# A change to a kernel

A Trainium2 kernel in Tile for eight cores. Each change is traced through the code before it is run; then its result is given, and at the end why.

## The inputs

From the reference program:

~~~python
D_MODEL = 2048
BATCH = 1
SEQ = 256
DEPTH = 1
GRID_W = 64
NA_HEAD_DIM = 64
NA_WIDTH = D_MODEL // 2
NA_HEADS = NA_WIDTH // NA_HEAD_DIM
NA_WIN_ROWS = 8
NA_WIN_COLS = 16
HG_KEY_DIM = 128
HG_VAL_DIM = 128
HG_WIDTH = D_MODEL // 2
HG_HEADS = HG_WIDTH // HG_VAL_DIM
HG_KEY_WIDTH = HG_HEADS * HG_KEY_DIM
HG_CHUNK = 64
N_BRANCHES = 2
NORM_EPS = 1e-6
IN_COLS = 4 * NA_WIDTH + 3 * HG_KEY_WIDTH + 2 * HG_WIDTH + N_BRANCHES * D_MODEL
kernel_name = "hybrid_natten_hgrn2_gated_merge_encoder"
_drawn_inputs = setup_float32
def setup_float32(seed: int = 0) -> dict:
    key = jax.random.key(0)
    ks = jax.random.split(key, 11)
    f32 = jnp.float32
    nrm = lambda k, s: jax.random.normal(k, s, f32)
    x = nrm(ks[0], (BATCH, SEQ, D_MODEL))
    norm_pre_w = 1.0 + 0.02 * nrm(ks[1], (DEPTH, D_MODEL))
    w_in = nrm(ks[2], (DEPTH, D_MODEL, IN_COLS)) * D_MODEL ** -0.5
    b_gate = 0.02 * nrm(ks[3], (DEPTH, N_BRANCHES * D_MODEL))
    na_rel_bias = 0.1 * nrm(ks[4], (DEPTH, NA_HEADS, 2 * NA_WIN_ROWS - 1, 2 * NA_WIN_COLS - 1))
    hg_lb_logits = 0.5 * nrm(ks[5], (DEPTH + 1, 2, HG_KEY_WIDTH))
    hg_norm_w = 1.0 + 0.02 * nrm(ks[6], (DEPTH, HG_WIDTH))
    w_branch = nrm(ks[7], (DEPTH, NA_WIDTH + HG_WIDTH, D_MODEL)) * NA_WIDTH ** -0.5
    w_out = nrm(ks[8], (DEPTH, D_MODEL, D_MODEL)) * D_MODEL ** -0.5
    norm_post_w = 1.0 + 0.02 * nrm(ks[9], (DEPTH, D_MODEL))
    return {"x": x, "norm_pre_w": norm_pre_w, "w_in": w_in, "b_gate": b_gate,
            "na_rel_bias": na_rel_bias, "hg_lb_logits": hg_lb_logits, "hg_norm_w": hg_norm_w,
            "w_branch": w_branch, "w_out": w_out, "norm_post_w": norm_post_w}
def setup_float32(seed=0):
    import zlib
    import numpy as np
    out = dict(_drawn_inputs(seed))
    spreads = {}
    factors = {'b_gate': 8.0, 'na_rel_bias': 12.269, 'hg_norm_w': 11.446, 'norm_post_w': 11.275}
    for name, (base, spread) in spreads.items():
        noise = np.random.default_rng([zlib.crc32(name.encode()), seed]).standard_normal(out[name].shape)
        drawn = base * np.exp(spread * noise) if base else spread * noise
        out[name] = __import__('jax').numpy.asarray(drawn.astype(out[name].dtype))
    for name, factor in factors.items():
        out[name] = (out[name] * factor).astype(out[name].dtype)
    return out
def setup_inputs():
    return {k: jnp.asarray(v).astype(jnp.bfloat16) for k, v in setup_float32(0).items()}
~~~

## The kernel

This version passes the check below.

~~~python
from contextlib import ExitStack
import concourse.bass as bass
import concourse.tile as tile
from concourse import mybir
BF = mybir.dt.bfloat16
F32 = mybir.dt.float32
I8 = mybir.dt.int8
ACT = mybir.ActivationFunctionType
ALU = mybir.AluOpType
AX = mybir.AxisListType
GROUP = [list(range(8))]
ALL8 = ("core_a", "core_b", "hbm")
T = 256
D = 2048
KC = 16
EPS = 1e-6
CLAMP = -40.0
def input_shard_spec():
    return {
        "na_rel_bias": (None, ALL8, None, None),
        "hg_lb_logits": (None, None, ALL8),
        "hg_norm_w": (None, ALL8),
        "w_branch": (None, None, ALL8),
        "w_out": (None, None, ALL8),
        "norm_post_w": (None, ALL8),
    }
def kernel(tc, ins, outs):
    nc = tc.nc
    V, S, G, PE, SP = nc.vector, nc.scalar, nc.gpsimd, nc.tensor, nc.sync
    x, w_in = ins["x"], ins["w_in"]
    out = outs[0]
    PSUM = bass.MemoryType.PSUM
    with tc.tile_pool(name="sb", bufs=1) as sb, tc.tile_pool(name="wk", bufs=2) as wk, tc.tile_pool(
        name="ps", bufs=4, space=PSUM
    ) as ps, ExitStack() as sched:
        ptx = ExitStack()
        ptp = ptx.enter_context(tc.tile_pool(name="pt", bufs=1, space=PSUM))
        def bank(dt=F32):
            return ps.tile([128, 512 if dt == F32 else 1024], dt, name="bank", tag="bank")
        def gbank():
            return pgp.tile([128, 512], F32, name="gbank", tag="gbank")
        def lbank():
            return plp.tile([128, 512], F32, name="lbank", tag="lbank")
        sched.enter_context(tc.manual_schedule())
        epst = sb.tile([128, 1], F32, name="epst")
        G.memset(epst[:], EPS)
        one1 = sb.tile([128, 1], F32, name="one1")
        G.memset(one1[:], 1.0)
        def rsqrt(dst, src, scale):
            S.activation(out=dst, in_=src, func=ACT.Ln, scale=scale, bias=epst[:, 0:1])
            S.activation(out=dst, in_=dst, func=ACT.Exp, scale=-0.5)
        zz = sb.tile([128, 512], BF, name="zz")
        V.memset(zz[:], 0.0)
        S.preload_act_table_set("natural_log_exp_and_others")
        xs = [sb.tile([128, D], BF, name=f"xs{tt}") for tt in range(2)]
        for tt in range(2):
            SP.dma_start(out=xs[tt][:], in_=x[0, tt * 128 : (tt + 1) * 128, :])
        pid = SP.partition_id()
        vpid = V.partition_id()
        vec = sb.tile([KC + 5, 128], BF, name="vec")
        S.dma_start(out=vec[0:KC, :], in_=ins["norm_pre_w"][0, :].rearrange("(k p) -> k p", p=128))
        S.dma_start(out=vec[KC : KC + 4, :], in_=ins["hg_lb_logits"][:, :, :].rearrange("l d p -> (l d) p"))
        S.dma_start(out=vec[KC + 4 : KC + 5, :], in_=ins["hg_norm_w"][:, :])
        def split(name, n):
            return [sb.tile([128, KC // 2, n], BF, name=f"{name}{h}") for h in range(2)]
        def of(t):
            return lambda k: t[k // 8][:, k % 8, :]
        def load_cols(t, base, parts=(0, 1)):
            n = t[0].shape[2]
            for h in parts:
                SP.dma_start(
                    out=t[h][:],
                    in_=w_in[0, h * 1024 : (h + 1) * 1024, bass.ds(pid * n + base, n)].rearrange("(k p) c -> p k c", p=128),
                )
        def load_full(t, src, order=(0, 1)):
            for h in order:
                SP.dma_start(out=t[h][:], in_=src[0, h * 1024 : (h + 1) * 1024, :].rearrange("(k p) c -> p k c", p=128))
        def hold(*tiles):
            for t in tiles:
                G.memset(t[:, 0, 0:1], 0.0)
        def load_sec(w, base):
            for j in range(4):
                SP.dma_start(
                    out=w[j][:],
                    in_=w_in[0, bass.ds((pid % 2) * 1024, 1024), bass.ds((pid // 2) * 1024 + (base + j * 256), 256)].rearrange("(k p) c -> p k c", p=128),
                )
        (t_hz,) = (split(n, 128) for n in ("w_hz",))
        w_hg = [sb.tile([128, 8, 256], BF, name=f"w_hg{j}") for j in range(4)]
        w_na = [sb.tile([128, 8, 256], BF, name=f"w_na{j}") for j in range(4)]
        t_ga, t_gb = w_hg[0:2], w_hg[2:4]
        t_wb, t_wo = (split(n, 256) for n in ("wb", "wo"))
        w_hz, w_ga, w_gb, wb, wo = (of(t) for t in (t_hz, t_ga, t_gb, t_wb, t_wo))
        load_sec(w_hg, 4096)
        load_sec(w_na, 0)
        ident = sb.tile([128, 128], BF, name="ident")
        G.memset(ident[:], 1.0)
        G.affine_select(out=ident[:], in_=ident[:], pattern=[[-1, 128]], compare_op=ALU.is_equal, fill=0.0, base=0, channel_multiplier=1)
        scs = sb.tile([128, 8], F32, name="scs")
        G.memset(scs[:], 1.0)
        G.memset(scs[:, 0:2], 0.125)
        scl = sb.tile([128, 1], F32, name="scl")
        V.tensor_copy(scl[:], scs[:, bass.ds(vpid, 1)])
        oEa = [sb.tile([128, 8, 128], BF, name=f"oEa{tt}") for tt in range(2)]
        oEb = sb.tile([128, 8, T], BF, name="oEb")
        yE = [[sb.tile([128, 8, 128], BF, name=f"yE{tt}{c}") for c in range(2)] for tt in range(2)]
        zE = [[sb.tile([128, 8, 128], BF, name=f"zE{tt}{n}") for n in range(2)] for tt in range(2)]
        sE = [sb.tile([128, 8, 2], BF, name=f"sE{tt}") for tt in range(2)]
        ra = sb.tile([128, 8, T], BF, name="ra")
        rah = sb.tile([128, 8, T], BF, name="rah")
        bufs = oEa + [oEb] + yE[0] + yE[1] + zE[0] + zE[1] + sE + [ra, rah]
        cc = sched.enter_context(tc.collective(replica_groups=GROUP, shared_outs=[t[:] for t in bufs], sems=len(bufs)))
        used = []
        def gather(dst, src, **pat):
            sem = cc.sems[len(used)]
            used.append(sem)
            inc = cc.remote_dma_broadcast_einops(dst, src, remote_sem=sem, **(pat or {"repeat": "R p f -> S p R f"}))
            cc.wait_inc(sem, inc, acquire=[dst])
        ones = sb.tile([128, 128], BF, name="ones")
        G.memset(ones[:], 1.0)
        onef = sb.tile([128, 128], F32, name="onef")
        G.memset(onef[:], 1.0)
        z16 = sb.tile([128, 2, 2, T], BF, name="z16")
        G.memset(z16[:], 0.0)
        lf1 = sb.tile([128, 2, 32], F32, name="lf1")
        lf2 = sb.tile([128, 2, 32], F32, name="lf2")
        G.memset(lf1[:], 0.0)
        G.memset(lf2[:], 0.0)
        qz = sb.tile([128, 2, T], BF, name="qz")
        G.memset(qz[:], 0.0)
        mf = sb.tile([128, 2, 2, 16], I8, name="mf")
        mb = sb.tile([128, 2, 2, 16], I8, name="mb")
        for m_, sgn in ((mf, 1), (mb, -1)):
            G.memset(m_[:], 1)
            for b in range(4):
                blk = m_[32 * b : 32 * b + 32, :, :, :]
                G.affine_select(out=blk, in_=blk, pattern=[[0, 2], [16 * sgn, 2], [sgn, 16]], compare_op=ALU.is_ge, fill=0.0, base=0, channel_multiplier=-sgn)
                if sgn == 1:
                    G.affine_select(out=blk, in_=blk, pattern=[[0, 2], [-16, 2], [0, 16]], compare_op=ALU.is_ge, fill=0.0, base=0, channel_multiplier=1)
                else:
                    G.affine_select(out=blk, in_=blk, pattern=[[0, 2], [16, 2], [0, 16]], compare_op=ALU.is_ge, fill=0.0, base=15, channel_multiplier=-1)
        flip = sb.tile([128, 128], BF, name="flip")
        G.memset(flip[:], 0.0)
        for p0 in (0, 64):
            G.memset(flip[p0 : p0 + 64, p0 : p0 + 64], 1.0)
            G.affine_select(out=flip[p0 : p0 + 64, p0 : p0 + 64], in_=flip[p0 : p0 + 64, p0 : p0 + 64], pattern=[[1, 64]], compare_op=ALU.is_equal, fill=0.0, base=-63, channel_multiplier=1)
        mk = sb.tile([128, 6, 64], BF, name="mk")
        G.memset(mk[:], 0.0)
        for p0 in (0, 64):
            lo, hi = mk[p0 : p0 + 64, :, 0:48], mk[p0 : p0 + 64, :, 16:64]
            G.affine_select(out=lo, in_=lo, pattern=[[0, 6], [1, 48]], compare_op=ALU.is_ge, fill=-1e30, base=-55, channel_multiplier=1)
            G.affine_select(out=hi, in_=hi, pattern=[[0, 6], [-1, 48]], compare_op=ALU.is_ge, fill=-1e30, base=54, channel_multiplier=-1)
        xT = sb.tile([128, KC, T], BF, name="xT")
        ss = sb.tile([128, 2, 4], F32, name="ss")
        rs = sb.tile([128, 2], F32, name="rs")
        vecf = sb.tile([128, KC + 5], F32, name="vecf")
        npwf = vecf
        pwm = bank()
        for _ in range(6):
            PE.matmul(pwm[:], lhsT=zz[:, 0:128], rhs=zz[:], start=True, stop=True)
        V.memset(ss[:], 0.0)
        junk = [sb.tile([128, D], BF, name=f"junk{tt}") for tt in range(2)]
        def sumsq(tt, j, c0, c1, c2):
            S.activation(out=junk[tt][:, c0:c1], in_=xs[tt][:, c0:c1], func=ACT.Square, accum_out=ss[:, tt, j : j + 1])
            V.scalar_tensor_tensor(out=junk[tt][:, c1:c2], in0=xs[tt][:, c1:c2], scalar=1.0, in1=xs[tt][:, c1:c2], op0=ALU.mult, op1=ALU.mult, accum_out=ss[:, tt, j + 1 : j + 2])
        pnw = bank(BF)
        sumsq(0, 0, 0, 1024, D)
        sumsq(1, 0, 0, 640, 1152)
        pts = [ptp.tile([128, 4, T], BF, name=f"pt{b}") for b in range(4)]
        def xpose(tt, b):
            for kk in range(4):
                k = b * 4 + kk
                PE.transpose(pts[b][:, kk, tt * 128 : tt * 128 + 128], xs[tt][:, k * 128 : (k + 1) * 128], ident[:])
        def xevac_v(b):
            V.tensor_tensor(out=xT[:, b * 4 : b * 4 + 4, :], in0=pts[b][:], in1=vecf[:, b * 4 : b * 4 + 4].unsqueeze(2).to_broadcast([128, 4, T]), op=ALU.mult)
        def xevac_s(b):
            for kk in range(4):
                k = b * 4 + kk
                S.activation(out=xT[:, k, :], in_=pts[b][:, kk, :], func=ACT.Copy, scale=vecf[:, k : k + 1])
        xTh = sb.tile([128, 8, T], BF, name="xTh")
        def xhalf(b):
            V.tensor_copy(xTh[:, b * 4 : b * 4 + 4, :], xT[:, bass.ds((vpid % 2) * 8 + b * 4, 4), :])
        for b in (0, 2, 1, 3):
            xpose(0, b)
        PE.transpose(pnw[:, 0 : KC + 5], vec[:], ident[0 : KC + 5, 0 : KC + 5])
        V.tensor_copy(vecf[:], pnw[:, 0 : KC + 5])
        for b in (0, 2, 1, 3):
            xpose(1, b)
        dl = sb.tile([128, 2, 2], F32, name="dl")
        xevac_v(0)
        xevac_s(2)
        xhalf(0)
        xevac_v(1)
        xevac_s(3)
        xhalf(1)
        sumsq(1, 2, 1152, 1600, D)
        V.tensor_reduce(out=rs[:], in_=ss[:], axis=AX.X, op=ALU.add)
        rsqrt(rs[:], rs[:], 1.0 / D)
        dg = sb.tile([128, 2, 128], F32, name="dg")
        V.tensor_tensor(out=dl[:, 0, :], in0=vecf[:, KC + 2 : KC + 4], in1=vecf[:, KC : KC + 2], op=ALU.subtract)
        V.tensor_tensor(out=dl[:, 1, :], in0=vecf[:, KC : KC + 2], in1=vecf[:, KC + 2 : KC + 4], op=ALU.subtract)
        S.activation(out=dg[:, 0, :], in_=ident[:], func=ACT.Copy, scale=rs[:, 0:1])
        V.tensor_scalar(out=dg[:, 1, :], in0=ident[:], scalar1=rs[:, 1:2], scalar2=None, op0=ALU.mult)
        S.activation(out=dl[:], in_=dl[:], func=ACT.Exp)
        lb2 = sb.tile([128, 2, 2], F32, name="lb2")
        V.tensor_scalar(out=lb2[:], in0=dl[:], scalar1=1.0, scalar2=None, op0=ALU.add)
        V.reciprocal(out=lb2[:], in_=lb2[:])
        lnol = sb.tile([128, 2], F32, name="lnol")
        S.activation(out=lnol[:], in_=lb2[:, 1, :], func=ACT.Ln)
        rrow = sb.tile([128, T], F32, name="rrow")
        def times_rrow(dst, src, n):
            V.tensor_tensor(out=dst, in0=src, in1=bass.AP(tensor=rrow[:].tensor, offset=rrow[:].offset, ap=[list(rrow[:].ap[0]), [0, n], [1, T]]), op=ALU.mult)
        def rrow_mm():
            pr = bank()
            for tt in range(2):
                PE.matmul(pr[:, tt * 128 : tt * 128 + 128], lhsT=onef[:], rhs=dg[:, tt, :], start=True, stop=True)
            S.copy(rrow[:], pr[:, 0:T])
        def projT(dst, w, k0=0, k1=KC):
            for k in range(k0, k1):
                PE.matmul(dst, lhsT=w(k), rhs=xT[:, k, :], start=(k == 0), stop=(k == KC - 1))
        def sec_mm(w, j, rhs, p, ks):
            for k, dd in [(k, dd) for k in ks for dd in range(2)] if ks else [(k, dd) for dd in range(2) for k in range(8)]:
                first, last = (k == ks[0], k == ks[-1]) if ks else (k == 0, k == 7)
                PE.matmul(p[dd], lhsT=w[j][:, k, dd * 128 : dd * 128 + 128], rhs=rhs[:, k, :], start=first, stop=last)
        def two(split=False):
            p = bank()
            return [p[:, 0:T], bank()[:, 0:T] if split else p[:, T : 2 * T]]
        ph = sb.tile([128, 8, T], BF, name="ph")
        xTn = sb.tile([128, 8, T], BF, name="xTn")
        ptx.close()
        plp = sched.enter_context(tc.tile_pool(name="pl", bufs=2, space=PSUM))
        pgp = sched.enter_context(tc.tile_pool(name="pg", bufs=2, space=PSUM))
        for j in range(4):
            p = two(j == 0)
            sec_mm(w_hg, j, xTh, p, list(range(8)) if j == 0 else None)
            if j == 0:
                rrow_mm()
            for dd in range(2):
                times_rrow(ph[:, 2 * j + dd : 2 * j + dd + 1, :], p[dd].unsqueeze(1), 1)
            if j in (0, 1):
                times_rrow(xTn[:, 4 * j : 4 * j + 4, :], xTh[:, 4 * j : 4 * j + 4, :], 4)
        gather(rah[:], ph[:], rearrange="R p s f -> s p R f")
        hold(t_ga[0])
        load_cols(t_ga, 9216)
        NBW = 5 * 31 + 64
        nbx = sb.tile([128, 2, NBW], BF, name="nbx")
        nb = sb.tile([128, 2, 6, 64], BF, name="nb")
        for r in range(2):
            SP.dma_start(
                out=nbx[r * 64 : r * 64 + 64, :, :],
                in_=bass.AP(tensor=ins["na_rel_bias"], offset=(5 - r) * 31 - 48, ap=[[1, 64], [465, 2], [1, NBW]]),
            )
        bg = sb.tile([4, 128], BF, name="bg")
        for b in range(2):
            SP.dma_start(out=bg[2 * b : 2 * b + 2, :], in_=ins["b_gate"][0, bass.ds(pid * 256 + 2048 * b, 256)].rearrange("(c p) -> c p", p=128))
        load_cols(t_gb, 9216 + 2048, (0,))
        qk = sb.tile([128, 3, T], F32, name="qk")
        ZW = 264
        Z = sb.tile([128, 2, ZW], F32, name="Z")
        V.memset(Z[:, :, 0:1], 0.0)
        zt = Z[:]
        fst = [None, None]
        rahs = rah[:].rearrange("p (s m) t -> p s m t", m=2)
        def forget_a(d):
            fl = wk.tile([128, T], F32, name="fl")
            fst[d] = fl
            V.tensor_tensor(out=fl[:], in0=rahs[:, 1 + d, 0, :], in1=rahs[:, 1 + d, 1, :], op=ALU.add)
            V.tensor_scalar(out=fl[:], in0=fl[:], scalar1=CLAMP, scalar2=None, op0=ALU.max)
        def forget_b(d):
            fl = fst[d]
            e = wk.tile([128, T], F32, name="e")
            S.activation(out=e[:], in_=fl[:], func=ACT.Exp, scale=-1.0)
            l1 = wk.tile([128, T], F32, name="l1")
            S.activation(out=l1[:], in_=e[:], func=ACT.Ln, bias=one1[:, 0:1])
            l2 = wk.tile([128, T], F32, name="l2")
            S.activation(out=l2[:], in_=e[:], func=ACT.Ln, scale=lb2[:, 0, d : d + 1], bias=one1[:, 0:1])
            V.tensor_tensor_scan(out=Z[:, d, 1 : 1 + T], data0=l2[:], data1=l1[:], initial=0.0, op0=ALU.add, op1=ALU.subtract)
            G.tensor_tensor(out=fl[:], in0=fl[:], in1=l1[:], op=ALU.add)
            S.activation(out=qk[:, 2 * d, :], in_=fl[:], func=ACT.Exp, scale=-1.0, bias=lnol[:, d : d + 1])
        def zap(off, dims):
            return bass.AP(tensor=zt.tensor, offset=zt.offset + off, ap=[list(zt.ap[0])] + dims)
        def rel(dst, blk, ref):
            n = T // blk
            V.tensor_tensor(
                out=dst.rearrange("p d (n b) -> p d n b", b=blk),
                in0=zap(1, [[ZW - 1, 2], [blk, n], [1, blk]]),
                in1=zap(ref, [[ZW, 2], [blk, n], [0, blk]]),
                op=ALU.subtract)
        lvl, dvs = {}, {}
        def level_a(B):
            dv = sb.tile([128, 2, T], F32, name=f"dv{B}")
            dvs[B] = dv
            rel(dv[:], 2 * B, B)
            dvv = dv[:].rearrange("p d (n h b) -> p (d n) h b", h=2, b=B)
            S.activation(out=dvv[:, :, 0, :], in_=dvv[:, :, 0, :], func=ACT.Exp, scale=-1.0)
            S.activation(out=dvv[:, :, 1, :], in_=dvv[:, :, 1, :], func=ACT.Exp, scale=1.0)
        def level_b(B):
            dv5 = dvs[B][:].rearrange("p d (n h b) -> p d n h b", h=2, b=B)
            q5 = qk[:].rearrange("p d (n h b) -> p d n h b", h=2, b=B)
            if B > 16:
                L = sb.tile([128, 2, T], BF, name=f"L{B}")
                L5 = L[:].rearrange("p d (n h b) -> p d n h b", h=2, b=B)
                V.tensor_tensor(out=L5[:, :, :, 0, :], in0=dv5[:, :, :, 0, :], in1=q5[:, 0:2, :, 0, :], op=ALU.mult)
                G.tensor_tensor(out=L5[:, :, :, 1, :], in0=dv5[:, :, :, 1, :], in1=q5[:, 1:3, :, 1, :], op=ALU.mult)
                lvl[B] = L
            else:
                zv = z16[:].rearrange("p d w (n h b) -> p d w n h b", h=2, b=16)
                for d in range(2):
                    V.tensor_tensor(out=zv[:, d, d, :, 0, :], in0=dv5[:, d, :, 0, :], in1=q5[:, d, :, 0, :], op=ALU.mult)
                    G.tensor_tensor(out=zv[:, d, 1 - d, :, 1, :], in0=dv5[:, d, :, 1, :], in1=q5[:, d + 1, :, 1, :], op=ALU.mult)
        def level_mm(B):
            L = lvl[B]
            for n in range(T // (2 * B)):
                lo, mid, hi = n * 2 * B, n * 2 * B + B, (n + 1) * 2 * B
                for d in range(2):
                    s0, s1 = (lo, mid) if d == 0 else (mid, hi)
                    t0, t1 = (mid, hi) if d == 0 else (lo, mid)
                    PE.matmul(ppv[s0 % 128 : s0 % 128 + B, s0 // 128, t0:t1], lhsT=L[:, d, s0:s1], rhs=L[:, d, t0:t1], start=True, stop=True)
        pa = sb.tile([128, 8, T], BF, name="pa")
        def na_mm(j, engines):
            p = two(j == 3)
            sec_mm(w_na, j, xTn, p, None)
            for dd, e in enumerate(engines):
                if e == "s":
                    S.activation(out=pa[:, 2 * j + dd, :], in_=p[dd], func=ACT.Copy, scale=scl[:, 0:1])
                else:
                    V.tensor_scalar(out=pa[:, 2 * j + dd, :], in0=p[dd], scalar1=scl[:, 0:1], scalar2=None, op0=ALU.mult)
        def turn(dst, r4):
            for kt in range(2):
                for m in range(2):
                    PE.matmul(dst[:, kt * 128 : kt * 128 + 128], lhsT=r4[:, m, kt * 128 : kt * 128 + 128], rhs=ident[:], start=(m == 0), stop=(m == 1))
        gt = sb.tile([128, 2, 2, T], F32, name="gt")
        def gate_mm(pg, c, wg, h):
            for k in range(4 * h, 4 * h + 4):
                PE.matmul(pg[:, 0:T], lhsT=wg(k)[:, c * 128 : c * 128 + 128], rhs=xT[:, k, :], start=(k == 0), stop=(k == KC - 1))
        def gate_pre(b, c, pg):
            V.tensor_tensor(out=gt[:, b, c, :], in0=pg[:, 0:T], in1=rrow[:], op=ALU.mult)
        def gate_tanh(b, c):
            S.activation(out=gt[:, b, c, :], in_=gt[:, b, c, :], func=ACT.Tanh, scale=0.5, bias=bgf[:, 2 * b + c : 2 * b + c + 1])
        na_mm(0, "ss")
        for d in range(2):
            forget_a(d)
        na_mm(1, "vv")
        for d in range(2):
            forget_b(d)
        V.tensor_tensor(out=qk[:, 1, :], in0=rahs[:, 0, 0, :], in1=rahs[:, 0, 1, :], op=ALU.add)
        na_mm(2, "vs")
        level_a(128)
        level_a(64)
        na_mm(3, "sv")
        gather(ra[:], pa[:], rearrange="R p s f -> s p R f")
        hold(t_hz[0])
        load_cols(t_hz, 8192)
        load_cols(t_gb, 9216 + 2048, (1,))
        load_full(t_wb, ins["w_branch"])
        wpost = sb.tile([128, 256], BF, name="wpost")
        SP.dma_start(out=wpost[:], in_=bass.AP(tensor=ins["norm_post_w"], offset=0, ap=[[0, 128], [1, 256]]))
        hv = sb.tile([128, 2, 128], BF, name="hv")
        pv = lbank()
        pp = lbank()
        ppv = pp[:].rearrange("p (a t) -> p a t", t=T)
        turn(pv, rahs[:, 3, :, :])
        level_b(128)
        level_a(32)
        level_b(64)
        level_a(16)
        S.copy(hv[:].rearrange("p k d -> p (k d)"), pv[:, 0:T])
        dm = sb.tile([128, 2, T], F32, name="dm")
        rel(dm[:], 16, 8)
        V.tensor_scalar(out=dm[:], in0=dm[:], scalar1=-80.0, scalar2=80.0, op0=ALU.max, op1=ALU.min)
        ep = sb.tile([128, 2, T], F32, name="ep")
        en = sb.tile([128, 2, T], F32, name="en")
        S.activation(out=ep[:], in_=dm[:], func=ACT.Exp)
        S.activation(out=en[:], in_=dm[:], func=ACT.Exp, scale=-1.0)
        pga = [gbank(), gbank()]
        for c in range(2):
            for h in range(4):
                gate_mm(pga[c], c, w_ga, h)
        for B in (128, 64):
            level_mm(B)
        za = sb.tile([128, T], F32, name="za")
        zb = sb.tile([128, T], F32, name="zb")
        sga = sb.tile([128, T], F32, name="sga")
        sgb = sb.tile([128, T], F32, name="sgb")
        oTb = sb.tile([128, T], BF, name="oTb")
        ras = ra[:].rearrange("p (s m) t -> p s m t", m=2)
        kT = sb.tile([128, T], BF, name="kT")
        def qadd(h):
            hs = slice(h * 64, h * 64 + 64)
            V.tensor_tensor(out=qz[hs, h, :], in0=ras[hs, 0, 0, :], in1=ras[hs, 0, 1, :], op=ALU.add)
        def sigmoid_clamped(dst, z):
            S.activation(out=dst, in_=z, func=ACT.Exp, scale=-1.0)
            S.activation(out=dst, in_=dst, func=ACT.Ln, bias=one1[:, 0:1])
            S.activation(out=dst, in_=dst, func=ACT.Exp, scale=-1.0)
        qadd(0)
        V.tensor_tensor(out=kT[:], in0=ras[:, 1, 0, :], in1=ras[:, 1, 1, :], op=ALU.add)
        qadd(1)
        for h in range(2):
            G.tensor_tensor(
                out=nb[:, h, :, :], in0=bass.AP(tensor=nbx[:].tensor, offset=nbx[:].offset + h * NBW, ap=[list(nbx[:].ap[0]), [31, 6], [1, 64]]),
                in1=mk[:], op=ALU.add)
        level_b(32)
        level_b(16)
        lq = sb.tile([128, 2, T], BF, name="lq")
        lk = sb.tile([128, 2, T], BF, name="lk")
        V.tensor_tensor(out=lq[:, 0, :], in0=ep[:, 0, :], in1=qk[:, 1, :], op=ALU.mult)
        G.tensor_tensor(out=lk[:, 1, :], in0=ep[:, 1, :], in1=qk[:, 2, :], op=ALU.mult)
        V.tensor_tensor(out=lk[:, 0, :], in0=en[:, 0, :], in1=qk[:, 0, :], op=ALU.mult)
        V.tensor_tensor(out=lq[:, 1, :], in0=en[:, 1, :], in1=qk[:, 1, :], op=ALU.mult)
        G.tensor_tensor(out=za[:], in0=ras[:, 3, 0, :], in1=ras[:, 3, 1, :], op=ALU.add)
        G.tensor_scalar(out=za[:], in0=za[:], scalar1=CLAMP, scalar2=None, op0=ALU.max)
        sps, mxs, pes, sms = [], [], [], []
        for qt in range(2):
            sp = bank()
            spv = sp[:].rearrange("p (h t) -> p h t", t=T)
            sps.append(spv)
            for h in range(2):
                PE.matmul(spv[:, h, :], lhsT=qz[:, h, qt * 128 : qt * 128 + 128], rhs=kT[:], start=True, stop=False)
                PE.matmul(spv[:, h, :], lhsT=flip[:], rhs=nb[:, h, 2 - 2 * qt : 6 - 2 * qt, :].rearrange("p j c -> p (j c)"), start=False, stop=True)
            mx = wk.tile([128, 2], F32, name="mx")
            V.tensor_reduce(out=mx[:], in_=spv, axis=AX.X, op=ALU.max, negate=True)
            mxs.append(mx)
            pe = wk.tile([128, 2, T], BF, name="pe")
            sm = wk.tile([128, 2], F32, name="sm")
            pes.append(pe)
            sms.append(sm)
            for h in range(2):
                S.activation(out=pe[:, h, :], in_=spv[:, h, :], func=ACT.Exp, bias=mx[:, h : h + 1], accum_out=sm[:, h : h + 1])
        pw = bank()
        turn(pw, ras[:, 2, :, :])
        av = sb.tile([128, 2, 128], BF, name="av")
        V.tensor_copy(av[:], pw[:, 0:T].rearrange("p (k d) -> p k d", k=2))
        for c in range(2):
            gate_pre(0, c, pga[c])
        sigmoid_clamped(sga[:], za[:])
        pz = bank()
        projT(pz[:, 0:T], w_hz, 0, KC)
        pl = lbank()
        plv = pl[:, 0:128].rearrange("p (v a t) -> p v a t", v=2, a=2)
        level_mm(32)
        for a in range(2):
            for b in range(4):
                c0 = a * 128 + b * 32
                o = slice(b * 32, b * 32 + 32)
                for d in range(2):
                    PE.matmul(ppv[o, a, c0 : c0 + 32], lhsT=z16[:, d, 0, c0 : c0 + 32], rhs=z16[:, d, 1, c0 : c0 + 32], start=(d == 0), stop=(d == 1))
        for a in range(2):
            for b in range(4):
                c0 = a * 128 + b * 32
                o = slice(b * 32, b * 32 + 32)
                for d in range(2):
                    PE.matmul(plv[o, d, a, :], lhsT=lk[:, d, c0 : c0 + 32], rhs=lq[:, d, c0 : c0 + 32], start=True, stop=True)
        PTs = []
        for qt in range(2):
            V.reciprocal(out=sms[qt][:], in_=sms[qt][:])
            dq = wk.tile([128, 2, 128], BF, name="dq")
            for h in range(2):
                V.tensor_scalar(out=dq[:, h, :], in0=ident[:], scalar1=sms[qt][:, h : h + 1], scalar2=None, op0=ALU.mult)
            ptb = bank()
            pq_ = ptb[:].rearrange("p (h a t) -> p h a t", h=2, t=128)
            for h in range(2):
                for kt in range(2):
                    PE.matmul(pq_[:, h, kt, :], lhsT=pes[qt][:, h, kt * 128 : kt * 128 + 128], rhs=dq[:, h, :], start=True, stop=True)
            PTs.append((wk.tile([128, 2, 2, 128], BF, name="PT"), pq_))
        pT = sb.tile([128, 2, T], BF, name="pT")
        S.copy(pT[:, 0, :], ppv[:, 0, :])
        S.copy(pT[:, 1, :], ppv[:, 1, :])
        S.copy(PTs[0][0][:], PTs[0][1])
        S.copy(PTs[1][0][:], PTs[1][1])
        V.tensor_tensor(out=zb[:], in0=pz[:, 0:T], in1=rrow[:], op=ALU.mult)
        V.tensor_scalar(out=zb[:], in0=zb[:], scalar1=CLAMP, scalar2=None, op0=ALU.max)
        V.copy_predicated(lf1[:].rearrange("p a t -> p (a t)"), mf[:].rearrange("p a h t -> p (a h t)"), plv[:, 0, :, :].rearrange("p a t -> p (a t)"))
        V.copy_predicated(lf2[:].rearrange("p a t -> p (a t)"), mb[:].rearrange("p a h t -> p (a h t)"), plv[:, 1, :, :].rearrange("p a t -> p (a t)"))
        V.tensor_tensor(out=lf1[:], in0=lf1[:], in1=lf2[:], op=ALU.add)
        def diag(ap, b):
            return bass.AP(tensor=ap.tensor, offset=ap.offset + b * 32, ap=[list(ap.ap[0]), [T + 128, 2], [1, 32]])
        for b in range(4):
            o = slice(b * 32, b * 32 + 32)
            V.tensor_tensor(out=diag(pT[o, :, :], b), in0=diag(ppv[o, :, :], b), in1=lf1[o, :, :], op=ALU.add)
        G.tensor_tensor(out=za[:], in0=za[:], in1=sga[:], op=ALU.mult)
        pgb = [gbank(), gbank()]
        for h in (0, 1):
            gate_mm(pgb[0], 0, w_gb, h)
        oTa = [sb.tile([128, 128], BF, name=f"oTa{tt}") for tt in range(2)]
        for tt in range(2):
            ts = slice(tt * 128, tt * 128 + 128)
            poa = bank()
            for h in range(2):
                for kt in range(2):
                    PE.matmul(poa[:, h * 128 : (h + 1) * 128], lhsT=av[:, kt, :], rhs=PTs[tt][0][:, h, kt, :], start=(kt == 0), stop=(kt == 1))
            for h in range(2):
                hs = slice(h * 64, h * 64 + 64)
                V.tensor_tensor(out=oTa[tt][hs, :], in0=poa[hs, h * 128 : (h + 1) * 128], in1=za[hs, ts], op=ALU.mult)
            gather(oEa[tt][:], oTa[tt][:])
        hold(t_wo[0])
        load_full(t_wo, ins["w_out"], (0,))
        G.tensor_scalar(out=wpost[:], in0=wpost[:], scalar1=0.5, scalar2=None, op0=ALU.mult)
        po = bank()
        for st in range(2):
            PE.matmul(po[:, 0:T], lhsT=hv[:, st, :], rhs=pT[:, st, :], start=(st == 0), stop=(st == 1))
        osq = sb.tile([128, T], BF, name="osq")
        S.activation(out=osq[:], in_=po[:, 0:T], func=ACT.Square)
        ob = sb.tile([128, T], F32, name="ob")
        V.tensor_copy(ob[:], po[:, 0:T])
        sigmoid_clamped(sgb[:], zb[:])
        for h in (2, 3):
            gate_mm(pgb[0], 0, w_gb, h)
        pn = bank()
        PE.matmul(pn[:, 0:T], lhsT=ones[:], rhs=osq[:], start=True, stop=True)
        rb = sb.tile([128, T], F32, name="rb")
        rsqrt(rb[:], pn[:, 0:T], 1.0 / 128)
        bgf = sb.tile([128, 4], F32, name="bgf")
        pbg = bank(BF)
        PE.transpose(pbg[:, 0:4], bg[:], ident[0:4, 0:4])
        V.tensor_scalar(out=bgf[:], in0=pbg[:, 0:4], scalar1=0.5, scalar2=None, op0=ALU.mult)
        S.preload_act_table_set("exp_and_others")
        V.scalar_tensor_tensor(out=ob[:], in0=ob[:], scalar=vecf[:, KC + 4 : KC + 5], in1=zb[:], op0=ALU.mult, op1=ALU.mult)
        V.tensor_tensor(out=ob[:], in0=ob[:], in1=sgb[:], op=ALU.mult)
        V.tensor_tensor(out=oTb[:], in0=ob[:], in1=rb[:], op=ALU.mult)
        gather(oEb[:], oTb[:])
        hold(t_wo[1])
        load_full(t_wo, ins["w_out"], (1,))
        for h in range(4):
            gate_mm(pgb[1], 1, w_gb, h)
        for c in range(2):
            gate_tanh(0, c)
        for c in range(2):
            gate_pre(1, c, pgb[c])
            gate_tanh(1, c)
        S.preload_act_table_set("natural_log_exp_and_others")
        yT = [[sb.tile([128, 128], BF, name=f"yT{tt}{c}") for c in range(2)] for tt in range(2)]
        py = {}
        def y_mm(tt, c, b):
            if (tt, c) not in py:
                py[tt, c] = bank()[:, 0:256].rearrange("p (b t) -> p b t", b=2)
            ts = slice(tt * 128, tt * 128 + 128)
            for r in range(8):
                PE.matmul(py[tt, c][:, b, :], lhsT=wb(b * 8 + r)[:, c * 128 : c * 128 + 128], rhs=oEb[:, r, ts] if b else oEa[tt][:, r, :], start=(r == 0), stop=(r == 7))
        def y_out(tt, c):
            ts = slice(tt * 128, tt * 128 + 128)
            yg = wk.tile([128, 2, 128], F32, name="yg")
            V.scalar_tensor_tensor(out=yg[:], in0=gt[:, :, c, ts], scalar=1.0, in1=py[tt, c], op0=ALU.add, op1=ALU.mult)
            V.tensor_tensor(out=yT[tt][c][:], in0=yg[:, 0, :], in1=yg[:, 1, :], op=ALU.add)
            gather(yE[tt][c][:], yT[tt][c][:])
        y_mm(0, 0, 0)
        y_mm(0, 1, 0)
        y_mm(1, 0, 0)
        for c in range(2):
            y_mm(0, c, 1)
            y_out(0, c)
        y_mm(1, 1, 0)
        for c in range(2):
            y_mm(1, c, 1)
            y_out(1, c)
        px = [[gbank(), gbank()], [lbank(), lbank()]]
        for tt in range(2):
            for i in range(2):
                PE.matmul(px[tt][i][:], lhsT=ident[:], rhs=xs[tt][:, 1024 + i * 512 : 1536 + i * 512], start=True, stop=False)
        def rstd(tt):
            sst = wk.tile([128, 1], F32, name="sst")
            V.tensor_reduce(out=sst[:], in_=sE[tt][:, :, :], axis=AX.XY, op=ALU.add)
            rsqrt(sst[:], sst[:], 0.25 / D)
            return sst
        sst = [None, None]
        for tt in range(2):
            szb = wk.tile([128, 2], BF, name="szb")
            zm = [wk.tile([128, 128], BF, name=f"zm{n}") for n in range(2)]
            for n in range(2):
                pzz = bank()
                for c in range(2):
                    for r in range(8):
                        PE.matmul(pzz[:, 0:128], lhsT=yE[tt][c][:, r, :], rhs=wo(2 * r + c)[:, n * 128 : n * 128 + 128], start=(c == 0 and r == 0), stop=(c == 1 and r == 7))
                junk2 = wk.tile([128, 128], BF, name="junk2")
                if n == 0:
                    V.tensor_tensor(out=zm[n][:], in0=pzz[:, 0:128], in1=wpost[:, n * 128 : n * 128 + 128], op=ALU.mult)
                    gather(zE[tt][0][:], zm[0][:])
                with nc.allow_low_precision(reason="each of the 16 partial sums is rounded once"):
                    S.activation(out=junk2[:], in_=pzz[:, 0:128], func=ACT.Square, accum_out=szb[:, n : n + 1])
                if n == 1:
                    gather(sE[tt][:], szb[:])
                    V.tensor_tensor(out=zm[n][:], in0=pzz[:, 0:128], in1=wpost[:, n * 128 : n * 128 + 128], op=ALU.mult)
                    gather(zE[tt][1][:], zm[1][:])
        sst[0] = rstd(0)
        def put(tt, v, c0):
            SP.dma_start(out=out[0, tt * 128 : (tt + 1) * 128, c0 : c0 + 512], in_=v)
        for tt in range(2):
            f = sb.tile([128, 8, 256], BF, name=f"f{tt}")
            dz = wk.tile([128, 128], BF, name="dz")
            S.activation(out=dz[:], in_=ident[:], func=ACT.Copy, scale=sst[tt][:, 0:1])
            for n in range(2):
                cs = slice(n * 128, n * 128 + 128)
                V.tensor_scalar(out=f[:, 0:4, cs], in0=zE[tt][n][:, 0:4, :], scalar1=sst[tt][:, 0:1], scalar2=None, op0=ALU.mult)
            for i in range(2):
                r = 4 + 2 * i
                pxv = px[tt][i][:].rearrange("p (r n c) -> p r n c", r=2, n=2)
                for n in range(2):
                    PE.matmul(pxv[:, :, n, :], lhsT=dz[:], rhs=zE[tt][n][:, r : r + 2, :], start=False, stop=(n == 1))
            def fv(i):
                return f[:, 2 * i : 2 * i + 2, :].rearrange("p r c -> p (r c)")
            def addx(E, i):
                E.tensor_tensor(out=fv(i), in0=fv(i), in1=xs[tt][:, i * 512 : i * 512 + 512], op=ALU.add)
            if tt == 0:
                addx(V, 0)
                put(tt, fv(0), 0)
                addx(G, 1)
                sst[1] = rstd(1)
                V.tensor_copy(fv(2), px[tt][0][:])
                put(tt, fv(2), 1024)
                put(tt, fv(1), 512)
                late = (fv(3), px[tt][1])
            else:
                S.copy(late[0], late[1][:])
                put(0, late[0], 1536)
                for i in range(2):
                    addx(V, i)
                    put(tt, fv(i), 512 * i)
                    if i == 0:
                        S.copy(fv(2), px[tt][0][:])
                        put(tt, fv(2), 1024)
                S.copy(f[:, 6, :], px[tt][1][:, 0:256])
                V.tensor_copy(f[:, 7, :], px[tt][1][:, 256:512])
                put(tt, fv(3), 1536)
~~~

## The check

Each version is built for the chip and then run in the instruction-level simulator with its race detector on. The run must end, and the outputs must be finite and agree with the reference within bounds. A version can fail by a data race, a semaphore race, a deadlock, NaN or inf, wrong values, a read of memory that it has not written, or a refusal by the build. The simulator fills memory that was never written with NaN and refuses most reads of bytes that still belong to an earlier tile. Tile gives a tile its slot at its first write; tiles of one tag take their slots in the order in which the code first writes them, while other ready work may be reordered; a deadlock over slots is found when the kernel is built.

## Change 1, to the kernel above

~~~diff
--- before.py
+++ after.py
@@ -30,13 +30,17 @@
     x, w_in = ins["x"], ins["w_in"]
     out = outs[0]
     PSUM = bass.MemoryType.PSUM
+    PSUM = bass.MemoryType.PSUM
     with tc.tile_pool(name="sb", bufs=1) as sb, tc.tile_pool(name="wk", bufs=2) as wk, tc.tile_pool(
-        name="ps", bufs=4, space=PSUM
-    ) as ps, ExitStack() as sched:
+        name="ps", bufs=2, space=PSUM
+    ) as ps, tc.tile_pool(name="pg", bufs=2, space=PSUM) as pgp, ExitStack() as sched:
         ptx = ExitStack()
         ptp = ptx.enter_context(tc.tile_pool(name="pt", bufs=1, space=PSUM))
+        pools, turns = [ps], [0]
         def bank(dt=F32):
-            return ps.tile([128, 512 if dt == F32 else 1024], dt, name="bank", tag="bank")
+            p = pools[turns[0] // 2 % len(pools)]
+            turns[0] += 1
+            return p.tile([128, 512 if dt == F32 else 1024], dt, name="bank", tag="bank")
         def gbank():
             return pgp.tile([128, 512], F32, name="gbank", tag="gbank")
         def lbank():
@@ -87,9 +91,10 @@
         (t_hz,) = (split(n, 128) for n in ("w_hz",))
         w_hg = [sb.tile([128, 8, 256], BF, name=f"w_hg{j}") for j in range(4)]
         w_na = [sb.tile([128, 8, 256], BF, name=f"w_na{j}") for j in range(4)]
-        t_ga, t_gb = w_hg[0:2], w_hg[2:4]
-        t_wb, t_wo = (split(n, 256) for n in ("wb", "wo"))
+        t_gb = w_hg[0:2]
+        t_ga, t_wb, t_wo = (split(n, 256) for n in ("w_ga", "wb", "wo"))
         w_hz, w_ga, w_gb, wb, wo = (of(t) for t in (t_hz, t_ga, t_gb, t_wb, t_wo))
+        load_cols(t_ga, 9216, (0,))
         load_sec(w_hg, 4096)
         load_sec(w_na, 0)
         ident = sb.tile([128, 128], BF, name="ident")
@@ -158,10 +163,12 @@
         for _ in range(6):
             PE.matmul(pwm[:], lhsT=zz[:, 0:128], rhs=zz[:], start=True, stop=True)
         V.memset(ss[:], 0.0)
-        junk = [sb.tile([128, D], BF, name=f"junk{tt}") for tt in range(2)]
+        junk = [sb.tile([128, 1024], BF, name=f"junk{e}") for e in range(2)]
         def sumsq(tt, j, c0, c1, c2):
-            S.activation(out=junk[tt][:, c0:c1], in_=xs[tt][:, c0:c1], func=ACT.Square, accum_out=ss[:, tt, j : j + 1])
-            V.scalar_tensor_tensor(out=junk[tt][:, c1:c2], in0=xs[tt][:, c1:c2], scalar=1.0, in1=xs[tt][:, c1:c2], op0=ALU.mult, op1=ALU.mult, accum_out=ss[:, tt, j + 1 : j + 2])
+            if c1 > c0:
+                S.activation(out=junk[0][:, 0 : c1 - c0], in_=xs[tt][:, c0:c1], func=ACT.Square, accum_out=ss[:, tt, j : j + 1])
+            if c2 > c1:
+                V.scalar_tensor_tensor(out=junk[1][:, 0 : c2 - c1], in0=xs[tt][:, c1:c2], scalar=1.0, in1=xs[tt][:, c1:c2], op0=ALU.mult, op1=ALU.mult, accum_out=ss[:, tt, j + 1 : j + 2])
         pnw = bank(BF)
         sumsq(0, 0, 0, 1024, D)
         sumsq(1, 0, 0, 640, 1152)
@@ -192,7 +199,7 @@
         xevac_v(1)
         xevac_s(3)
         xhalf(1)
-        sumsq(1, 2, 1152, 1600, D)
+        sumsq(1, 2, 1152, D, D)
         V.tensor_reduce(out=rs[:], in_=ss[:], axis=AX.X, op=ALU.add)
         rsqrt(rs[:], rs[:], 1.0 / D)
         dg = sb.tile([128, 2, 128], F32, name="dg")
@@ -207,8 +214,8 @@
         lnol = sb.tile([128, 2], F32, name="lnol")
         S.activation(out=lnol[:], in_=lb2[:, 1, :], func=ACT.Ln)
         rrow = sb.tile([128, T], F32, name="rrow")
-        def times_rrow(dst, src, n):
-            V.tensor_tensor(out=dst, in0=src, in1=bass.AP(tensor=rrow[:].tensor, offset=rrow[:].offset, ap=[list(rrow[:].ap[0]), [0, n], [1, T]]), op=ALU.mult)
+        def times_rrow(dst, src, n, E=V):
+            E.tensor_tensor(out=dst, in0=src, in1=bass.AP(tensor=rrow[:].tensor, offset=rrow[:].offset, ap=[list(rrow[:].ap[0]), [0, n], [1, T]]), op=ALU.mult)
         def rrow_mm():
             pr = bank()
             for tt in range(2):
@@ -217,30 +224,45 @@
         def projT(dst, w, k0=0, k1=KC):
             for k in range(k0, k1):
                 PE.matmul(dst, lhsT=w(k), rhs=xT[:, k, :], start=(k == 0), stop=(k == KC - 1))
-        def sec_mm(w, j, rhs, p, ks):
+        def sec_mm(w, j, rhs, p, ks=None):
             for k, dd in [(k, dd) for k in ks for dd in range(2)] if ks else [(k, dd) for dd in range(2) for k in range(8)]:
-                first, last = (k == ks[0], k == ks[-1]) if ks else (k == 0, k == 7)
-                PE.matmul(p[dd], lhsT=w[j][:, k, dd * 128 : dd * 128 + 128], rhs=rhs[:, k, :], start=first, stop=last)
+                PE.matmul(p[dd], lhsT=w[j][:, k, dd * 128 : dd * 128 + 128], rhs=rhs[:, k, :], start=(k == 0), stop=(k == 7))
         def two(split=False):
             p = bank()
             return [p[:, 0:T], bank()[:, 0:T] if split else p[:, T : 2 * T]]
         ph = sb.tile([128, 8, T], BF, name="ph")
         xTn = sb.tile([128, 8, T], BF, name="xTn")
+        gt = sb.tile([128, 2, 2, T], F32, name="gt")
+        def gate_mm(pg, c, wg, h):
+            for k in range(4 * h, 4 * h + 4):
+                PE.matmul(pg[:, 0:T], lhsT=wg(k)[:, c * 128 : c * 128 + 128], rhs=xT[:, k, :], start=(k == 0), stop=(k == KC - 1))
+        def gate_pre(b, c, pg):
+            V.tensor_tensor(out=gt[:, b, c, :], in0=pg[:, 0:T], in1=rrow[:], op=ALU.mult)
+        def gate_tanh(b, c):
+            S.activation(out=gt[:, b, c, :], in_=gt[:, b, c, :], func=ACT.Tanh, scale=0.5, bias=bgf[:, 2 * b + c : 2 * b + c + 1])
+        pga = [gbank(), gbank()]
+        p0 = two(True)
+        for q in range(2):
+            for c in range(2):
+                gate_mm(pga[c], c, w_ga, q)
+            sec_mm(w_hg, 0, xTh, p0, range(4 * q, 4 * q + 4))
         ptx.close()
+        pools.append(sched.enter_context(tc.tile_pool(name="pm", bufs=2, space=PSUM)))
+        turns[0] = 2
         plp = sched.enter_context(tc.tile_pool(name="pl", bufs=2, space=PSUM))
-        pgp = sched.enter_context(tc.tile_pool(name="pg", bufs=2, space=PSUM))
+        rrow_mm()
         for j in range(4):
-            p = two(j == 0)
-            sec_mm(w_hg, j, xTh, p, list(range(8)) if j == 0 else None)
-            if j == 0:
-                rrow_mm()
+            p = two() if j else p0
+            if j:
+                sec_mm(w_hg, j, xTh, p)
             for dd in range(2):
                 times_rrow(ph[:, 2 * j + dd : 2 * j + dd + 1, :], p[dd].unsqueeze(1), 1)
-            if j in (0, 1):
-                times_rrow(xTn[:, 4 * j : 4 * j + 4, :], xTh[:, 4 * j : 4 * j + 4, :], 4)
+            if j == 0:
+                times_rrow(xTn[:, 0:4, :], xTh[:, 0:4, :], 4)
+                times_rrow(xTn[:, 4:8, :], xTh[:, 4:8, :], 4, G)
         gather(rah[:], ph[:], rearrange="R p s f -> s p R f")
-        hold(t_ga[0])
-        load_cols(t_ga, 9216)
+        hold(t_ga[1])
+        load_cols(t_ga, 9216, (1,))
         NBW = 5 * 31 + 64
         nbx = sb.tile([128, 2, NBW], BF, name="nbx")
         nb = sb.tile([128, 2, 6, 64], BF, name="nb")
@@ -252,6 +274,7 @@
         bg = sb.tile([4, 128], BF, name="bg")
         for b in range(2):
             SP.dma_start(out=bg[2 * b : 2 * b + 2, :], in_=ins["b_gate"][0, bass.ds(pid * 256 + 2048 * b, 256)].rearrange("(c p) -> c p", p=128))
+        load_cols(t_hz, 8192)
         load_cols(t_gb, 9216 + 2048, (0,))
         qk = sb.tile([128, 3, T], F32, name="qk")
         ZW = 264
@@ -265,17 +288,18 @@
             fst[d] = fl
             V.tensor_tensor(out=fl[:], in0=rahs[:, 1 + d, 0, :], in1=rahs[:, 1 + d, 1, :], op=ALU.add)
             V.tensor_scalar(out=fl[:], in0=fl[:], scalar1=CLAMP, scalar2=None, op0=ALU.max)
-        def forget_b(d):
-            fl = fst[d]
-            e = wk.tile([128, T], F32, name="e")
-            S.activation(out=e[:], in_=fl[:], func=ACT.Exp, scale=-1.0)
-            l1 = wk.tile([128, T], F32, name="l1")
-            S.activation(out=l1[:], in_=e[:], func=ACT.Ln, bias=one1[:, 0:1])
-            l2 = wk.tile([128, T], F32, name="l2")
-            S.activation(out=l2[:], in_=e[:], func=ACT.Ln, scale=lb2[:, 0, d : d + 1], bias=one1[:, 0:1])
-            V.tensor_tensor_scan(out=Z[:, d, 1 : 1 + T], data0=l2[:], data1=l1[:], initial=0.0, op0=ALU.add, op1=ALU.subtract)
-            G.tensor_tensor(out=fl[:], in0=fl[:], in1=l1[:], op=ALU.add)
-            S.activation(out=qk[:, 2 * d, :], in_=fl[:], func=ACT.Exp, scale=-1.0, bias=lnol[:, d : d + 1])
+        def forget_b():
+            es = [[wk.tile([128, T], F32, name=f"e{i}") for i in range(3)] for d in range(2)]
+            for d in range(2):
+                S.activation(out=es[d][0][:], in_=fst[d][:], func=ACT.Exp, scale=-1.0)
+            for d in range(2):
+                e, l1, l2 = es[d]
+                S.activation(out=l1[:], in_=e[:], func=ACT.Ln, bias=one1[:, 0:1])
+                S.activation(out=l2[:], in_=e[:], func=ACT.Ln, scale=lb2[:, 0, d : d + 1], bias=one1[:, 0:1])
+                V.tensor_tensor_scan(out=Z[:, d, 1 : 1 + T], data0=l2[:], data1=l1[:], initial=0.0, op0=ALU.add, op1=ALU.subtract)
+                G.tensor_tensor(out=fst[d][:], in0=fst[d][:], in1=l1[:], op=ALU.add)
+            for d in range(2):
+                S.activation(out=qk[:, 2 * d, :], in_=fst[d][:], func=ACT.Exp, scale=-1.0, bias=lnol[:, d : d + 1])
         def zap(off, dims):
             return bass.AP(tensor=zt.tensor, offset=zt.offset + off, ap=[list(zt.ap[0])] + dims)
         def rel(dst, blk, ref):
@@ -287,10 +311,14 @@
                 op=ALU.subtract)
         lvl, dvs = {}, {}
         def level_a(B):
+            level_rel(B)
+            level_exp(B)
+        def level_rel(B):
             dv = sb.tile([128, 2, T], F32, name=f"dv{B}")
             dvs[B] = dv
             rel(dv[:], 2 * B, B)
-            dvv = dv[:].rearrange("p d (n h b) -> p (d n) h b", h=2, b=B)
+        def level_exp(B):
+            dvv = dvs[B][:].rearrange("p d (n h b) -> p (d n) h b", h=2, b=B)
             S.activation(out=dvv[:, :, 0, :], in_=dvv[:, :, 0, :], func=ACT.Exp, scale=-1.0)
             S.activation(out=dvv[:, :, 1, :], in_=dvv[:, :, 1, :], func=ACT.Exp, scale=1.0)
         def level_b(B):
@@ -318,7 +346,7 @@
         pa = sb.tile([128, 8, T], BF, name="pa")
         def na_mm(j, engines):
             p = two(j == 3)
-            sec_mm(w_na, j, xTn, p, None)
+            sec_mm(w_na, j, xTn, p)
             for dd, e in enumerate(engines):
                 if e == "s":
                     S.activation(out=pa[:, 2 * j + dd, :], in_=p[dd], func=ACT.Copy, scale=scl[:, 0:1])
@@ -328,28 +356,20 @@
             for kt in range(2):
                 for m in range(2):
                     PE.matmul(dst[:, kt * 128 : kt * 128 + 128], lhsT=r4[:, m, kt * 128 : kt * 128 + 128], rhs=ident[:], start=(m == 0), stop=(m == 1))
-        gt = sb.tile([128, 2, 2, T], F32, name="gt")
-        def gate_mm(pg, c, wg, h):
-            for k in range(4 * h, 4 * h + 4):
-                PE.matmul(pg[:, 0:T], lhsT=wg(k)[:, c * 128 : c * 128 + 128], rhs=xT[:, k, :], start=(k == 0), stop=(k == KC - 1))
-        def gate_pre(b, c, pg):
-            V.tensor_tensor(out=gt[:, b, c, :], in0=pg[:, 0:T], in1=rrow[:], op=ALU.mult)
-        def gate_tanh(b, c):
-            S.activation(out=gt[:, b, c, :], in_=gt[:, b, c, :], func=ACT.Tanh, scale=0.5, bias=bgf[:, 2 * b + c : 2 * b + c + 1])
         na_mm(0, "ss")
         for d in range(2):
             forget_a(d)
+        V.tensor_tensor(out=qk[:, 1, :], in0=rahs[:, 0, 0, :], in1=rahs[:, 0, 1, :], op=ALU.add)
         na_mm(1, "vv")
-        for d in range(2):
-            forget_b(d)
-        V.tensor_tensor(out=qk[:, 1, :], in0=rahs[:, 0, 0, :], in1=rahs[:, 0, 1, :], op=ALU.add)
+        forget_b()
         na_mm(2, "vs")
-        level_a(128)
-        level_a(64)
+        level_rel(128)
+        level_rel(64)
         na_mm(3, "sv")
+        level_exp(128)
+        level_exp(64)
         gather(ra[:], pa[:], rearrange="R p s f -> s p R f")
-        hold(t_hz[0])
-        load_cols(t_hz, 8192)
+        hold(t_gb[1])
         load_cols(t_gb, 9216 + 2048, (1,))
         load_full(t_wb, ins["w_branch"])
         wpost = sb.tile([128, 256], BF, name="wpost")
@@ -358,7 +378,6 @@
         pv = lbank()
         pp = lbank()
         ppv = pp[:].rearrange("p (a t) -> p a t", t=T)
-        turn(pv, rahs[:, 3, :, :])
         level_b(128)
         level_a(32)
         level_b(64)
@@ -371,10 +390,12 @@
         en = sb.tile([128, 2, T], F32, name="en")
         S.activation(out=ep[:], in_=dm[:], func=ACT.Exp)
         S.activation(out=en[:], in_=dm[:], func=ACT.Exp, scale=-1.0)
-        pga = [gbank(), gbank()]
         for c in range(2):
-            for h in range(4):
+            for h in (2, 3):
                 gate_mm(pga[c], c, w_ga, h)
+        turn(pv, rahs[:, 3, :, :])
+        pz = bank()
+        projT(pz[:, 0:T], w_hz, 0, KC)
         for B in (128, 64):
             level_mm(B)
         za = sb.tile([128, T], F32, name="za")
@@ -394,6 +415,8 @@
         qadd(0)
         V.tensor_tensor(out=kT[:], in0=ras[:, 1, 0, :], in1=ras[:, 1, 1, :], op=ALU.add)
         qadd(1)
+        for c in range(2):
+            gate_pre(0, c, pga[c])
         for h in range(2):
             G.tensor_tensor(
                 out=nb[:, h, :, :], in0=bass.AP(tensor=nbx[:].tensor, offset=nbx[:].offset + h * NBW, ap=[list(nbx[:].ap[0]), [31, 6], [1, 64]]),
@@ -429,11 +452,10 @@
         turn(pw, ras[:, 2, :, :])
         av = sb.tile([128, 2, 128], BF, name="av")
         V.tensor_copy(av[:], pw[:, 0:T].rearrange("p (k d) -> p k d", k=2))
-        for c in range(2):
-            gate_pre(0, c, pga[c])
         sigmoid_clamped(sga[:], za[:])
-        pz = bank()
-        projT(pz[:, 0:T], w_hz, 0, KC)
+        pgb = [gbank(), gbank()]
+        for h in (0, 1):
+            gate_mm(pgb[0], 0, w_gb, h)
         pl = lbank()
         plv = pl[:, 0:128].rearrange("p (v a t) -> p v a t", v=2, a=2)
         level_mm(32)
@@ -477,9 +499,6 @@
             o = slice(b * 32, b * 32 + 32)
             V.tensor_tensor(out=diag(pT[o, :, :], b), in0=diag(ppv[o, :, :], b), in1=lf1[o, :, :], op=ALU.add)
         G.tensor_tensor(out=za[:], in0=za[:], in1=sga[:], op=ALU.mult)
-        pgb = [gbank(), gbank()]
-        for h in (0, 1):
-            gate_mm(pgb[0], 0, w_gb, h)
         oTa = [sb.tile([128, 128], BF, name=f"oTa{tt}") for tt in range(2)]
         for tt in range(2):
             ts = slice(tt * 128, tt * 128 + 128)
~~~

### Trace

1. Hunks in order.
   - Pools: a duplicate `PSUM =` line; `ps` drops from 4 to 2 slots; `pg` opens at the start; `bank()` picks a pool from `turns`.
   - `t_gb` becomes `w_hg[0:2]`; `t_ga` gets its own tiles; half 0 of `t_ga` loads early.
   - `junk` is halved and indexed per engine; `sumsq` skips empty ranges, and its last call becomes `(1, 2, 1152, D, D)`.
   - `times_rrow` takes an engine. `sec_mm` uses k==0 and k==7. The gate helpers move up; half of gate a and projection j=0 run before `ptx.close()`; pool `pm` is added; `rrow_mm` runs after it.
   - Holds and loads change for `t_ga[1]`, `t_hz` and `t_gb[1]`.
   - `forget_b` handles both directions with tags e0, e1, e2. `level_a` splits into rel and exp. The `qk[:, 1]` add moves up.
   - `turn(pv, ...)` moves down. `pz` and its projection move up; `gate_pre(0, c)` and `pgb` move up.

2. PSUM count. Before the close: ps 2 + pg 2 + pt 4 (each `[128, 4, 256]` bf16 = 2048 B) = 8 banks. After it: 2 + 2 + pm 2 + pl 2 = 8, so the capacity is exactly met.

3. Could `bank()` run out of slots? Before the close, `pwm` and `pnw` take ps, then `p0` takes both slots again. `pwm` has no reader and `pnw` is done after `V.tensor_copy(vecf[:], ...)`, so both free up. With `turns[0] = 2`: pr and j=1 in pm, j=2 and j=3 in ps, na 0 and 1 in pm, na 2 and the first of na 3 in ps, the second of na 3 (turn 10) and pz (11) in pm, sp0 and sp1 (12, 13) in ps, pw (14) and ptb0 (15) in pm, ptb1 and poa0 (16, 17) in ps, poa1 and po in pm.
   The tight point is ptb0 while pz still lives until the `zb` multiply. pw is freed by `V.tensor_copy(av[:], ...)`, issued earlier, so a pm slot is free. Even a wait for pz would resolve, since V reaches `zb` needing only `dq` and the finished projection. No cycle.

4. Does the early accumulation survive? `pga[0]`, `pga[1]`, `p0[0]` and `p0[1]` are four different banks. Start is given at k=0, then k=4..7 of `p0` continue, and `pga` gets k=8..15 later. The Trainium skill's PSUM page says that a second `first_mm` clears the bits of its whole bank and quadrants; none other is issued into these banks while their groups are open. `range(4 * q, ...)` is non-empty, so `if ks` takes the interleaved order. Sums are whole.

5. SBUF total, in bytes per partition. The sb tiles through `xT`: zz 1024, xs 8192, vec 256, t_hz 4096, w_hg and w_na 32768, t_ga, wb and wo 24576, ident 256, oEa and oEb 8192, yE 8192, zE 8192, sE 64, ra and rah 8192, ones 256, onef 512, z16 2048, lf 512, qz 1024, masks 128, flip 256, mk 768, xT 8192 = 117696. From junk to f: junk 4096, xTh 4096, dg and rrow 2048, ph and xTn 8192, nbx 896, nb 1536, bg 256, qk 3072, Z 2112, dv 8192, L 3072, pa and gt 8192, wpost and hv 1024, dm/ep/en 6144, za/zb/sga/sgb 4096, oTb and kT 1024, lq and lk 2048, av 512, pT 1024, oTa and osq 1024, ob and rb 2048, yT 1024, f 8192 = 73920. Small tiles are about 416. wk: 17408 + 256. The sum is 209696, against about 208 KiB, the usable size on the Trainium skill's SBUF page. It fits, by about 3,100 B.

6. `sumsq(1, 2, 1152, D, D)` writes 896 columns of `junk[0]` (1024 wide) and `ss[:, 1, 2]`; column 3 stays at the memset's 0.0. The other widths are 1024, 1024, 640 and 512. In bounds, and the squares still cover 0..2047 once.

7. The new GpSimd multiply writes `xTn[:, 4:8, :]` from `xTh` and `rrow`, all in SBUF, so the rule that GpSimd cannot reach PSUM is kept. `rrow` is written by `S.copy` in `rrow_mm`, which now precedes it.

8. Weights: `w_gb` k 0..7 reads `w_hg[0]`, loaded after its j=0 readers; k 8..15 reads `w_hg[1]`, loaded behind `hold(t_gb[1])`. `t_ga[1]` is loaded before `gate_mm` h 2, 3. `t_hz` loads before `projT`. Each read has its writer earlier in the code.

9. `forget_b`: two tiles for each of three tags with `bufs=2`, so all six can live at once. The scalar-engine order Exp, Exp, Ln x4, Exp, Exp waits on G's add only at its last pair. `level_exp` reads `dvs` that `level_rel` filled, and `level_b(128)` follows both. Sound.

10. The moved `turn`. Who writes `pv` before its reader? After `pv = lbank()` the remaining unchanged lines are `level_b(128)`, `level_a(32)`, `level_b(64)`, `level_a(16)`, then `S.copy(hv[:].rearrange("p k d -> p (k d)"), pv[:, 0:T])`. Is that copy among the lines moved? The hunk `-358,7` covers old lines from `pv = lbank()` to `level_b(64)`; the next starts at old line 371, `en = ...`. The six lines between (`level_a(16)`, the `S.copy`, `dm`, `rel`, the clamp, `ep`) are untouched. `turn(pv, rahs[:, 3, :, :])` now comes after `dm`, `ep`, `en` and the gate matmuls, so the copy reads `pv` before any instruction has written it.

11. Can anything put the write first? Dependencies are recorded in the order in which the code issues accesses, so the copy has no writer to wait for and `turn` would become a write after that read. `pv` gets its slot at its first write, which is this `turn`; at the copy the tile owns no bytes. Its pool lies in banks left by the transposes, so those bytes hold no data of this tile. No other line writes `pv`.

12. Consequence if it ran on: `hv` feeds `po` (`lhsT=hv[:, st, :]`), so the HGRN2 branch would be NaN or garbage. The read itself is met earlier.

13. Remaining places. `gate_pre(0, c)` now precedes `pgb`, which frees both pg slots for it. `pz` is read by the `zb` multiply after its projection.

14. Weighing: the only fault found is the read of `pv` before its write, certain on every schedule because the code order fixes it. It could surface as a builder complaint over a tile without a slot, or later as NaN, but its nature is a read of memory never written. The forecast is failure by that read.

Verdict before the run: it reads memory that it has not written, or goes out of bounds (chance of passing: 3 in 100).

### Result

The version read memory that it had not written, or went out of bounds.

~~~text
concourse.bass_interp.WorkerFailure: Worker process crashed during simulation: 1 (exit code 1), 2 (exit code 1), 3 (exit code 1), 4 (exit code 1), 6 (exit code 1), 7 (exit code 1), 8 (exit code 1)
Worker 1 raised RuntimeError: Attempt to read data for psum tensor lbank_568 (id: 20) accessed memory that's potentially conflicting with
- pt2_254 (line 175, id: 5)
(The other workers' errors are in this exception's `raised`, and on stderr.)
~~~

## Trying a fix

Step 10 found this fault. The message's `lbank_568` is `pv`, read by `S.copy` into `hv` before the moved `turn` writes it; `pt2_254`, line 175, is the transpose tile still owning those bytes. The copy must follow `turn`, which keeps the moved matmuls in place.

~~~diff
--- before.py
+++ after.py
@@ -383,5 +383,4 @@
         level_b(64)
         level_a(16)
-        S.copy(hv[:].rearrange("p k d -> p (k d)"), pv[:, 0:T])
         dm = sb.tile([128, 2, T], F32, name="dm")
         rel(dm[:], 16, 8)
@@ -395,4 +394,5 @@
                 gate_mm(pga[c], c, w_ga, h)
         turn(pv, rahs[:, 3, :, :])
+        S.copy(hv[:].rearrange("p k d -> p (k d)"), pv[:, 0:T])
         pz = bank()
         projT(pz[:, 0:T], w_hz, 0, KC)
~~~

The copy now has `turn` as its writer, and `hv` is still filled before `po`. The scalar engine waits there for the gate matmuls and `turn`, neither of which needs a later scalar instruction. `pv` is freed before `pl` needs its slot, and `pp` takes the other one. No tile is added, so space is unchanged. A fault hidden behind the first read remains possible, but the recounted pool turns show none. Chance of passing: 88 in 100.

The patched version passed the check.

The run confirms that the moved copy cures the fault in the simulator; the patched version was not run on a chip. The copy now waits for `turn`, which is the order that its data needs, and every matmul that change 1 moved stays where it put it. Given up is the copy's early place: the scalar work after it also waits for the gate matmuls. Putting `turn` back ahead of the copy would restore the same order, but it would take back that move of change 1.

## Why change 1 failed

Tile derives waits from the accesses recorded in code order, so a read issued ahead of its tile's first write has no writer of that tile to wait for. The check's description gives the deciding rule, a refusal of bytes that still belong to an earlier tile. Before the change, `turn` stood ahead of the copy and protected it. On a chip (not run) the copy would take PSUM's old contents into `hv` and so into `po`: wrong results, by the code.

The trace in hindsight. The forecast before the run of change 1 was right for the right cause. Step 10 decided it, and the message agrees with step 11 that the bytes came from the transposes.

Recounted, the SBUF total of 209696 bytes, the eight banks and the `bank()` turns hold.

Step 14 offered two ways for the fault to surface, a builder complaint or a later NaN; it surfaced in a third, since the program was built and the simulator refused the read itself.

The patched version keeps the exact bank count, the early `pga` and `p0` groups and the new pool order, which settles those doubts for the simulator only.

To carry over. When a change moves a write of a tile later or a read of it earlier, look up every read that needs that write, including those in unchanged lines between the hunks, and confirm that each still follows the write in code order.
